# A change to a kernel

A Trainium2 kernel in Tile for eight cores. Each change is traced through the code before it is run; then its result is given, and at the end why.

## The inputs

From the reference program:

~~~python
D_MODEL = 1024
BATCH = 1
SEQ = 1024
DEPTH = 2
GRID_W = 64
CTX_LEN = 256
D_MIX = D_MODEL
HEAD_DIM = 64
A_WIDTH = D_MIX // 2
A_HEADS = A_WIDTH // HEAD_DIM
A_KV_HEADS = A_HEADS // 4
A_GROUP = A_HEADS // A_KV_HEADS
B_WIDTH = D_MIX // 4
B_GROUPS = B_WIDTH // HEAD_DIM
CHUNK = 128
C_WIDTH = D_MIX // 4
C_HEADS = C_WIDTH // HEAD_DIM
C_QK_DIM = HEAD_DIM // 2
D_FF = 256 * ((8 * D_MODEL // 3 + 255) // 256)
CONV_W = 3
Q_BLOCK = 128
ROPE_THETA = 10000.0
EPS = 1e-6
N_MOD = 6
IN_SIZES = (A_WIDTH, A_KV_HEADS * HEAD_DIM, A_KV_HEADS * HEAD_DIM,
            B_WIDTH, B_WIDTH,
            C_WIDTH, C_WIDTH, C_WIDTH)
IN_SPLITS = tuple(int(s) for s in np.cumsum(IN_SIZES)[:-1])
D_IN = int(sum(IN_SIZES))
kernel_name = "hybrid_headgroup_dit_block"
_drawn_inputs = setup_float32
def setup_float32(seed: int = 0) -> dict:
    key = jax.random.key(0)
    ks = jax.random.split(key, 26)
    nrm = lambda k, shp: jax.random.normal(k, shp, jnp.float32)
    L, D = DEPTH, D_MODEL
    return {
        "x": nrm(ks[0], (BATCH, SEQ, D)),
        "c": nrm(ks[1], (BATCH, D)),
        "ctx": nrm(ks[2], (BATCH, CTX_LEN, D)),
        "c_ctx": nrm(ks[3], (D,)),
        "w_mod": nrm(ks[4], (L, D, N_MOD * D)) * (0.5 * D ** -0.5),
        "b_mod": nrm(ks[5], (L, N_MOD * D)) * 0.01,
        "g_pre_mix": 1.0 + 0.02 * nrm(ks[6], (L, D)),
        "g_post_mix": 1.0 + 0.02 * nrm(ks[7], (L, D)),
        "w_in": nrm(ks[8], (L, D, D_IN)) * D ** -0.5,
        "gq_a": 1.0 + 0.02 * nrm(ks[9], (L, HEAD_DIM)),
        "gk_a": 1.0 + 0.02 * nrm(ks[10], (L, HEAD_DIM)),
        "gv_b": 1.0 + 0.02 * nrm(ks[11], (L, B_WIDTH)),
        "w_s": nrm(ks[12], (L, B_GROUPS, CHUNK, CHUNK)) * CHUNK ** -0.5,
        "b_s": nrm(ks[13], (L, B_GROUPS, CHUNK)) * 0.02,
        "lam_q1": nrm(ks[14], (L, C_QK_DIM)) * 0.1,
        "lam_k1": nrm(ks[15], (L, C_QK_DIM)) * 0.1,
        "lam_q2": nrm(ks[16], (L, C_QK_DIM)) * 0.1,
        "lam_k2": nrm(ks[17], (L, C_QK_DIM)) * 0.1,
        "g_sub_c": 1.0 + 0.02 * nrm(ks[18], (L, HEAD_DIM)),
        "w_out": nrm(ks[19], (L, D_MIX, D)) * D_MIX ** -0.5,
        "g_pre_ffn": 1.0 + 0.02 * nrm(ks[20], (L, D)),
        "g_post_ffn": 1.0 + 0.02 * nrm(ks[21], (L, D)),
        "w_up": nrm(ks[22], (L, D, 2 * D_FF)) * D ** -0.5,
        "w_conv": nrm(ks[23], (L, CONV_W, 2 * D_FF)) * CONV_W ** -0.5,
        "b_conv": nrm(ks[24], (L, 2 * D_FF)) * 0.02,
        "w_down": nrm(ks[25], (L, D_FF, D)) * D_FF ** -0.5,
    }
def setup_float32(seed=0):
    import zlib
    import numpy as np
    out = dict(_drawn_inputs(seed))
    spreads = {}
    factors = {'g_pre_mix': 6.336,
     'g_post_mix': 6.464,
     'gq_a': 8.0,
     'gk_a': 8.0,
     'gv_b': 8.0,
     'b_s': 8.0,
     'lam_q1': 8.0,
     'lam_k1': 6.3,
     'lam_q2': 5.409,
     'lam_k2': 3.505,
     'g_sub_c': 55.915,
     'g_pre_ffn': 5.271,
     'g_post_ffn': 7.007,
     'b_conv': 5.467}
    for name, (base, spread) in spreads.items():
        noise = np.random.default_rng([zlib.crc32(name.encode()), seed]).standard_normal(out[name].shape)
        drawn = base * np.exp(spread * noise) if base else spread * noise
        out[name] = __import__('jax').numpy.asarray(drawn.astype(out[name].dtype))
    for name, factor in factors.items():
        out[name] = (out[name] * factor).astype(out[name].dtype)
    return out
def setup_inputs():
    return {k: jnp.asarray(v).astype(jnp.bfloat16) for k, v in setup_float32(0).items()}
~~~

## The kernel

This version passes the check below. Parts that the changes do not touch are left out, as marked.

~~~python
import numpy as np
import ml_dtypes
import concourse.bass as bass
from concourse import mybir
F32 = mybir.dt.float32
BF = mybir.dt.bfloat16
H16 = mybir.dt.float16
AF = mybir.ActivationFunctionType
ALU = mybir.AluOpType
AX = mybir.AxisListType
L = 2
D = 1024
KT = 8
NX = 128
NC = 32
C0 = 130
NT = 162
NFF = 22
EPS = 1e-6
ALL8 = [list(range(8))]
def input_shard_spec():
    r8 = ("core_a", "core_b", "hbm")
    return {
        "x": (None, r8, None),
        "ctx": (None, "core_a", None),
        "c": (None, r8),
        "c_ctx": (r8,),
        "w_mod": (None, r8, None),
    }
# ... lines 30 to 42 left out
def _rope():
# ... lines 44 to 48 left out
    for idx, dim in ((0, 64), (2, 32)):
# ... lines 50 to 57 left out
        sn = (np.sin(a) * sgn).T.reshape(128, 8, 128).transpose(1, 0, 2)
        t[:, :, idx, :NX] = cs
        t[:, :, idx + 1, :NX] = sn
    return t.reshape(8, 128, 4 * NT)
def kernel(tc, ins, outs):
    import contextlib
    import math
    nc = tc.nc
    with contextlib.ExitStack() as es:
        _body(tc, nc, ins, outs, es, math)
def _body(tc, nc, ins, outs, es, math):
    pid = nc.partition_id()
    quarter = pid % 4
    cst = es.enter_context(tc.sbuf_pool(name="cst", bufs=1))
    wpool = es.enter_context(tc.sbuf_pool(name="wring", bufs=6))
    act = es.enter_context(tc.sbuf_pool(name="act", bufs=1))
    wk = es.enter_context(tc.sbuf_pool(name="wk", bufs=2))
    def wtile():
        return wpool.tile([128, 4096], BF, name="wt")
    fence = [None, [], None]
    def order(i, dep):
        tc.add_manual_dep(i.ins, getattr(dep, "ins", dep).name, mybir.DependencyInfo(mybir.DependencyClass.NoSync, mybir.DependencyReason.DATA),
                          reason="act table order")
    def A(*args, **kw):
        i = nc.scalar.activation(*args, **kw)
        if args[2] not in (AF.Copy, AF.Square, AF.Identity):
            if fence[0] is not None:
                order(i, fence[0])
            fence[1].append(i)
        return i
    def act_set(name):
        if fence[2] == name:
            return
        i = nc.scalar.preload_act_table_set(name)
        for s in fence[1]:
            order(i, s)
        if fence[0] is not None:
            order(i, fence[0])
        fence[:] = [i, [], name]
    strict = [False, None]
    def mm(*args, **kw):
        i = nc.tensor.matmul(*args, **kw)
        if strict[0]:
            if strict[1] is not None:
                order(i, strict[1])
            strict[1] = i
        return i
    LNEXP, GELU, SILU = "natural_log_exp_and_others", "gelu_apprx_tanh_and_others", "silu_and_others"
    act_set(LNEXP)
    x_tok = act.tile([128, D], BF, name="x_tok")
    c_tok = act.tile([128, D], BF, name="c_tok")
    consts = cst.tile([128, 11, 128], BF, name="consts")
    rope = cst.tile([128, 4, NT], F32, name="rope")
# ... lines 111 to 113 left out
    permC32 = cst.tile([128, 128], F32, name="permC32")
    rtab = nc.inline_tensor(_rope(), name="rtab")
    rows = cst.tile([128, 5, 128], BF, name="rows")
    gqk = cst.tile([4, 64], BF, name="gqk")
    bs8 = cst.tile([8, 128], BF, name="bs8")
    cc2 = cst.tile([128, 2], BF, name="cc2")
    held = {}
    def ld(hold=None, **kw):
        i = nc.sync.dma_start(**kw)
        if hold is not None:
            held.setdefault(hold, []).append(i)
    def release(name, trigger):
        for i in held.pop(name, []):
            tc.add_manual_dep(i.ins, getattr(trigger, "ins", trigger).name,
                              mybir.DependencyInfo(mybir.DependencyClass.Sync, mybir.DependencyReason.DATA), reason="after the exchange")
# ... lines 129 to 136 left out
    def ld_g(i, hold=None):
        ld(hold, out=rows[16 * i:16 * i + 16, 0, :], in_=ins[G4[i]][:, :].rearrange("l (k p) -> (l k) p", p=128))
# ... lines 139 to 144 left out
    wrow = cst.tile([88, 3, 128], BF, name="wrow")
    ws_raw = act.tile([128, L * 4, 128], BF, name="ws_raw")
# ... lines 147 to 152 left out
    gvb = cst.tile([128, L, 256], BF, name="gvb")
    gsb = cst.tile([128, L, 64], BF, name="gsb")
    lamv = cst.tile([128, 4, L, 32], BF, name="lamv")
    def load_small():
        ld("k0", out=gvb[:].rearrange("p l f -> p (l f)"),
           in_=ins["gv_b"][:, :].rearrange("l f -> (l f)").partition_broadcast(128))
        ld("k0", out=gsb[:].rearrange("p l f -> p (l f)"),
           in_=ins["g_sub_c"][:, :].rearrange("l f -> (l f)").partition_broadcast(128))
        for i, n in enumerate(("lam_q1", "lam_k1", "lam_q2", "lam_k2")):
            ld("k0", out=lamv[:, i].rearrange("p l f -> p (l f)"),
               in_=ins[n][:, :].rearrange("l f -> (l f)").partition_broadcast(128))
    W = [dict() for _ in range(L)]
    def load_win(l):
        W[l]["in"] = [None] * 4
        for b in (1, 0, 3, 2):
            hold = None if l > 0 else ("mod" if b != 2 else "k0")
            wv = wtile()[:].rearrange("p (k f) -> p k f", k=8)
            ld(hold, out=wv, in_=ins["w_in"][l][:, b * 512:b * 512 + 512].rearrange("(k p) f -> p k f", p=128))
            W[l]["in"][b] = wv
            if l == 0 and b == 1:
                ld("mod", out=rope[:].rearrange("p a b -> p (a b)"),
                   in_=rtab[bass.ds(pid, 1), :, :].rearrange("o p f -> (o p) f"))
    def load_rest(l):
        W[l]["out"] = []
        for b in range(2):
            wv = wtile()[:].rearrange("p (k f) -> p k f", k=8)
            ld("kc%d" % l, out=wv, in_=ins["w_out"][l][:, b * 512:b * 512 + 512].rearrange("(k p) f -> p k f", p=128))
            W[l]["out"].append(wv)
        W[l]["up"] = []
        W[l]["dn"] = []
        for gi in range(11):
            wv = wtile()[:].rearrange("p (k s f) -> p k s f", k=8, s=2)
            for s in range(2):
                c = s * 2816 + gi * 256
                ld("kc%d" % l, out=wv[:, :, s, :], in_=ins["w_up"][l][:, c:c + 256].rearrange("(k p) f -> p k f", p=128))
            W[l]["up"].append(wv)
            if gi % 2 == 1 or gi == 10:
                b = gi // 2
                nk = 4 if b < 5 else 2
                w2v = wtile()[:, 0:nk * 1024].rearrange("p (k f) -> p k f", k=nk)
                ld("kc%d" % l, out=w2v, in_=ins["w_down"][l][b * 512:b * 512 + nk * 128, :].rearrange("(k p) f -> p k f", p=128))
                W[l]["dn"].append(w2v)
    ld("mod", out=ws_raw[:], in_=ins["w_s"][:, :, :, :].rearrange("l g p q -> p (l g) q"))
    load_win(0)
    load_small()
    for i, (ll, c0_, c1_) in enumerate(((0, 2048, 6144), (1, 0, 4096), (1, 4096, 6144))):
        wm.append(wtile())
        ld("k0", out=wm[-1][:, 0:c1_ - c0_], in_=ins["w_mod"][ll][:, c0_:c1_])
    load_rest(0)
    load_win(1)
    load_rest(1)
    ident, ones_k, blk64 = consts[:, 0, :], consts[:, 1, :], consts[:, 2, :]
    permA = consts[:, 3, :]
    id16 = cst.tile([128, 128], H16, name="id16")
    epst = cst.tile([128, 1], F32, name="epst")
    nc.gpsimd.memset(epst[:], EPS)
    def gather(dst, src, pattern="R p f -> S p R f", **kw):
        with tc.collective(replica_groups=ALL8, shared_outs=[dst], sems=1) as cc:
            (recv,) = cc.sems
            cc.remote_dma_broadcast_einops(dst, src, remote_sem=recv, repeat=pattern, **kw)
            cc.wait_inc(recv, 16, acquire=[dst])
            return cc.last_trigger
    def psum(stack, name, bufs):
        return stack.enter_context(tc.psum_pool(name=name, bufs=bufs, reuse_waits="tile"))
    import contextlib
    st = contextlib.ExitStack()
    pM = psum(es, "pM", 2)
    pS = psum(es, "pS", 1)
    pp = psum(st, "pp", 5)
    def one(shape=None, dt=F32):
        return pp.tile(shape or [128, 512], dt, name="one")
    hT = act.tile([128, KT, NT], H16, name="hT")
    hL = act.tile([128, KT, NT], H16, name="hL")
    yT = act.tile([128, KT, NT], H16, name="yT")
    ksa = act.tile([128, 160], H16, name="ksa")
    ksc = act.tile([128, 2, 2, 160], H16, name="ksc")
    vsrc = act.tile([128, 390], H16, name="vsrc")
    vcs = act.tile([32, 390], H16, name="vcs")
    MS = 64.0
    kala = act.tile([128, 8, 2, 160], H16, name="kala")
    kalc = act.tile([128, 8, 8, 160], H16, name="kalc")
    kcca = act.tile([128, 2, 2, 128], H16, name="kcca")
    kccc = act.tile([128, 8, 2, 128], H16, name="kccc")
    qa = act.tile([128, 8, NT], H16, name="qa")
    qc = act.tile([128, 8, NT], H16, name="qc")
    sg0 = cst.tile([128, 2], F32, name="sg0")
    scf = cst.tile([128, 2], F32, name="scf")
    sc = cst.tile([128, 2, 2], BF, name="sc")
# ... lines 241 to 247 left out
    mp0 = cst.tile([128, 32], F32, name="mp0")
    mp1 = cst.tile([128, 160], F32, name="mp1")
    ms0 = cst.tile([128, 8, 32], F32, name="ms0")
    mod0 = cst.tile([128, 16, 2], F32, name="mod0")
    mod1 = cst.tile([128, 80, 2], F32, name="mod1")
    v0 = cst.tile([128, 64], F32, name="v0")
    vbm = cst.tile([128, 96], F32, name="vbm")
    vbc = cst.tile([128, 88], F32, name="vbc")
    vwc = cst.tile([128, 3, 88], F32, name="vwc")
    def mods(n, src, dst, ps):
        for i in range(n):
            mm(ps[:, 4 * i:4 * i + 4], src(i), scv, start=True, stop=True)
        nc.vector.tensor_reduce(dst, ps[:, 0:4 * n].rearrange("p (i u v) -> p i v u", u=2, v=2), axis=AX.X, op=ALU.add)
# ... lines 261 to 264 left out
    def fill(ap, v, after=None):
        i = nc.gpsimd.memset(ap.bitcast(F32), v)
        if after is not None:
            order(i, after)
    fill(kala[64:128].rearrange("p r v t -> p (r v t)"), msw)
    fill(qa[64:128].rearrange("p h t -> p (h t)"), 0.0)
    fill(qc[96:128].rearrange("p h t -> p (h t)"), 0.0)
    nc.gpsimd.memset(yT[:, :, NX:C0], 0.0)
    nc.gpsimd.memset(vsrc[:].rearrange("p (h e) -> p h e", e=65)[:, :, 64:65], 1.0)
    nc.gpsimd.memset(vcs[:].rearrange("p (h e) -> p h e", e=65)[:, :, 64:65], 1.0)
    def small(shape=None, dt=F32):
        return pS.tile(shape or [128, 512], dt, name="ms")
    def cols(dst, src, w, act=False):
        ps = one([128, 1024], BF)
        nc.tensor.transpose(ps[:, 0:w], src, ident[0:w, 0:w])
        if act:
            A(dst, ps[:, 0:w], AF.Copy)
        else:
            nc.vector.tensor_copy(dst, ps[:, 0:w])
    xT = act.tile([128, KT, NT], F32, name="xT")
    nc.gpsimd.memset(xT[:, :, NX:C0], 0.0)
    cT = act.tile([128, KT, 128], F32, name="cT")
    sq0 = wk.tile([128, KT, NT], BF, name="sq", bufs=1)
    sq0c = act.tile([128, KT, 128], BF, name="c_tok")
    for src in (x_tok, c_tok):
        ps = one([128, 8, 128], BF)
        for k in range(KT):
            nc.tensor.transpose(ps[:, k, :], src[:, 128 * k:128 * k + 128], ident)
        if src is x_tok:
            nc.vector.tensor_copy(xT[:, :, 0:NX], ps[:])
            A(sq0[:, :, 0:NX], ps[:], AF.Square)
        else:
            nc.vector.tensor_copy(xT[:, :, C0:NT], ps[:, :, bass.ds(quarter * 32, 32)])
            A(sq0[:, :, NX:NT], xT[:, :, NX:NT], AF.Square)
            psc = ps
    cols(v0[:], rows[0:64, 0, :], 64)
    cols(vbm[:], rows[0:96, 1, :], 96)
    gain = lambda i, l: v0[:, 16 * i + 8 * l:16 * i + 8 * l + 8].unsqueeze(2).broadcast_to([128, 8, 2])
    nc.vector.tensor_reduce(mod0[:].rearrange("p a b -> p (a b)"), ms0[:].rearrange("p r f -> p f r"), axis=AX.X, op=ALU.add)
    nc.vector.tensor_tensor(mod0[:], mod0[:], vbm[:, 0:16].unsqueeze(2).broadcast_to([128, 16, 2]), op=ALU.add)
    def modv(l, n):
        i = l * 48 + n * 8
        return mod0[:, i:i + 8, :] if i < 16 else mod1[:, i - 16:i - 8, :]
    gvec = cst.tile([128, L, 4, 8, 2], F32, name="gvec")
    def make_gains(l, which):
        for w in which:
            o = gvec[:, l, w]
            if w < 2:
                nc.vector.scalar_tensor_tensor(o, modv(l, 3 * w + 1), 1.0, gain(2 * w, l), op0=ALU.add, op1=ALU.mult)
            else:
                nc.vector.tensor_tensor(o, modv(l, 3 * (w - 2) + 2), gain(2 * (w - 2) + 1, l), op=ALU.mult)
    make_gains(0, [0])
    def late_mod_steps(ps):
        for i in range(80):
            mm(ps[:, 4 * i:4 * i + 4], wm[1 + i // 32][:, 128 * (i % 32):128 * (i % 32) + 128], scv, start=True, stop=True)
            yield
    def late_mod(ps):
        nc.vector.tensor_reduce(mp1[:].rearrange("p (i v) -> p i v", v=2), ps[:, 0:320].rearrange("p (i u v) -> p i v u", u=2, v=2), axis=AX.X, op=ALU.add)
        ms1 = act.tile([128, 8, 160], F32, name="gt16")
        gather(ms1[:], mp1[:])
        return ms1
    def late_mod2(ms1):
        order(nc.vector.tensor_reduce(mod1[:].rearrange("p a b -> p (a b)"), ms1[:].rearrange("p r f -> p f r"), axis=AX.X, op=ALU.add), lastm[0])
        nc.vector.tensor_tensor(mod1[:], mod1[:], vbm[:, 16:96].unsqueeze(2).broadcast_to([128, 80, 2]), op=ALU.add)
        make_gains(0, [1, 2, 3])
        make_gains(1, [0, 1, 2, 3])
    def bcol(v, k0, k1, i, w):
        return v[:, k0:k1, i:i + 1].broadcast_to([128, k1 - k0, w])
    def rstd_of(ps_ap, shape, name):
        r = wk.tile(shape, F32, name=name, bufs=1)
        rv = r[:]
        A(rv, ps_ap, AF.Ln, bias=epst[:])
        A(rv, rv, AF.Exp, scale=-0.5)
        return r
    def colsum(sq, n):
        ps = one()
        for k in range(KT):
            mm(ps[:, 0:n], ones_k, sq[:, k, 0:n], start=(k == 0), stop=(k == KT - 1))
        return ps
    HV = ((0, 4), (4, 8))
    EV = ((nc.vector, 0, 5), (nc.gpsimd, 5, 8))
    EP = ((nc.vector, 0, 3), (nc.vector, 3, 5), (nc.gpsimd, 5, 8))
    lastp, lastm = [None], [None]
    def prestat(src, n, sq=None, name="rs"):
        if sq is None:
            sq = wk.tile([128, KT, NT], BF, name="sq", bufs=1)
            for e, k0, k1 in EP:
                A(sq[:, k0:k1, 0:n], src[:, k0:k1, 0:n], AF.Square)
        return rstd_of(colsum(sq, n)[:, 0:n], [128, n], name)
    def prenorm(src, n, segs, G, B, dst, sq=None, r=None, pool=False, after=None):
        f = wk.tile([128, KT, NT], F32, name="xa", bufs=1)
        if r is None:
            r = prestat(src, n, sq)
        for k0, k1 in HV:
            for a0, a1, v in segs:
                o = (nc.gpsimd if pool else nc.vector).tensor_tensor(f[:, k0:k1, a0:a1], src[:, k0:k1, a0:a1], bcol(G, k0, k1, v, a1 - a0), op=ALU.mult)
                if after is not None:
                    order(o, after)
        for e, k0, k1 in ((nc.gpsimd, 0, 8),) if pool else EP:
            e.tensor_tensor(f[:, k0:k1, 0:n], f[:, k0:k1, 0:n], r[:].unsqueeze(1).broadcast_to([128, k1 - k0, n]), op=ALU.mult)
            for a0, a1, v in segs:
                lastp[0] = e.tensor_tensor(dst(k0, k1, a0, a1), f[:, k0:k1, a0:a1], bcol(B, k0, k1, v, a1 - a0), op=ALU.add)
        return f
    def lowpart(f, segs, B, hi, lo):
        t = wk.tile([128, KT, NT], F32, name="lt", bufs=1)
        for e, k0, k1 in EV:
            e.tensor_tensor(t[:, k0:k1], f[:, k0:k1], hi[:, k0:k1], op=ALU.subtract)
            for a0, a1, v in segs:
                e.tensor_tensor(lo[:, k0:k1, a0:a1], t[:, k0:k1, a0:a1], bcol(B, k0, k1, v, a1 - a0), op=ALU.add)
    def postnorm(acc, n, segs, G):
        sq = wk.tile([128, KT, NT], BF, name="sq", bufs=1)
        f = wk.tile([128, KT, NT], F32, name="xa", bufs=1)
        for b in range(3):
            w = min(3, 8 - 3 * b)
            ab = acc[b][:, 0:w, 0:n]
            A(sq[:, 3 * b:3 * b + w, 0:n], ab, AF.Square)
        r = rstd_of(colsum(sq, n)[:, 0:n], [128, n], "rs")
        for b in range(3):
            w = min(3, 8 - 3 * b)
            for a0, a1, v in segs:
                nc.vector.tensor_tensor(f[:, 3 * b:3 * b + w, a0:a1], acc[b][:, 0:w, a0:a1], bcol(G, 3 * b, 3 * b + w, v, a1 - a0), op=ALU.mult)
        for e, k0, k1 in EP:
            e.tensor_tensor(f[:, k0:k1, 0:n], f[:, k0:k1, 0:n], r[:].unsqueeze(1).broadcast_to([128, k1 - k0, n]), op=ALU.mult)
            e.tensor_tensor(xT[:, k0:k1, 0:n], xT[:, k0:k1, 0:n], f[:, k0:k1, 0:n], op=ALU.add)
    def view3(t):
        return t[:, 0:3 * NT].rearrange("p (a n) -> p a n", a=3)
    SX, SXC = [(0, NX, 0)], [(0, C0, 0), (C0, NT, 1)]
    rtb = cst.tile([128, L, 4, NT], F32, name="rtb")
    wsT = cst.tile([128, L, 4, 128], BF, name="wsT")
    wsTc = cst.tile([128, 4, 32], BF, name="wsTc")
    bsb = cst.tile([128, L, 2, 128], F32, name="bsb")
    bsbc = cst.tile([128, 2, 32], F32, name="bsbc")
    neglam = cst.tile([128, L], F32, name="neglam")
    gs = cst.tile([128, L, 64], F32, name="gs")
    nc.gpsimd.tensor_copy(id16[:], ident)
    g64 = cst.tile([64, 4], BF, name="g64")
    vg = cst.tile([128, 2, 4], F32, name="vg")
    ps = one([128, 1024], BF)
    nc.tensor.transpose(ps[0:64, 0:4], gqk[:], ident[0:4, 0:4])
    nc.vector.tensor_copy(g64[:], ps[0:64, 0:4])
    ps = one()
    for i in range(2):
        mm(ps[:, 4 * i:4 * i + 4], consts[0:64, 4 + i, :], g64[:], start=True, stop=True)
    nc.vector.tensor_copy(vg[:], ps[:, 0:8].rearrange("p (a b) -> p a b", a=2))
    def make_rtb(l, i):
        for j in range(2):
            o = nc.gpsimd.tensor_scalar(rtb[:, l, 2 * i + j], rope[:, j], vg[:, j, 2 * i + l:2 * i + l + 1], None, op0=ALU.mult)
            order(o, lastp[0])
    def late_prep():
        for j in range(3):
            cols(vwc[:, j], wrow[:, j, :], 88, True)
        cols(vbc[:], rows[0:88, 2, :], 88, True)
        for l in range(L):
            ps = one([128, 8, 128], BF)
            for g in range(4):
                nc.tensor.transpose(ps[:, g, :], ws_raw[:, 4 * l + g, :], ident)
            A(wsT[:, l], ps[:, 0:4, :], AF.Copy)
        ps = one()
        for i in range(4):
            mm(ps[:, 128 * i:128 * i + 128], consts[0:8, 7 + i, :], bs8[:], start=True, stop=True)
        A(bsb[:].rearrange("p l a q -> p (l a q)"), ps[:], AF.Copy)
        nc.vector.tensor_copy(wsTc[:], wsT[:, 0, :, bass.ds(quarter * 32, 32)])
        nc.vector.tensor_copy(bsbc[:], bsb[:, 0, :, bass.ds(quarter * 32, 32)])
    for l in range(L):
        last = l == L - 1
        win = W[l]["in"]
        wcol = lambda k, c, n: win[c // 512][:, k, c % 512:c % 512 + n]
        nq_ = NX if last else NT
        if l > 0:
            st = contextlib.ExitStack()
            pp = psum(st, "pp%d" % l, 5)
        act_set(LNEXP)
        B0 = modv(l, 0)
        f = prenorm(xT, NT, SXC, gvec[:, l, 0], B0, lambda k0, k1, a0, a1: hT[:, k0:k1, a0:a1], sq=sq0 if l == 0 else None)
        if l == 0:
            make_rtb(0, 1)
            make_rtb(0, 0)
            A(cT[:], psc[:], AF.Copy)
            for k0, k1 in HV:
                A(sq0c[:, k0:k1], cT[:, k0:k1], AF.Square)
        vall = act.tile([128, 8, 390], H16, name="vall")
        vcall = act.tile([128, 2, 390], H16, name="vcall")
        if l > 0:
            nc.gpsimd.memset(qa[64:65], 0.0)
            nc.gpsimd.memset(qc[96:97], 0.0)
        gu = act.tile([128, 2, NT], F32, name="gu")
        def proj(cols_, n, srcs, mid=None):
            pv = view3(one())
            for i, cc_ in enumerate(cols_):
                for si, src in enumerate(srcs):
                    for k in range(KT):
                        mm(pv[:, i, 0:n], cc_(k), src[:, k, 0:n], start=(i == 0 and si == 0 and k == 0),
                           stop=(si == len(srcs) - 1 and k == KT - 1), skip_group_check=True)
                if i == 0 and mid is not None:
                    mid()
            return pv[:, 0:len(cols_), 0:n]
        def rope_a1(pv, m, n):
            b16 = wk.tile([128, 2, NT], H16, name="rb")
            sq = wk.tile([128, 2, NT], BF, name="hsq")
            A(b16[:, 0:m, 0:n], pv, AF.Copy)
            A(sq[:, 0:m, 0:n], pv, AF.Square)
            return b16, sq
        def rope_a2(pv, b16, sq, m, n, cs, sn, dsts):
            pr = view3(one())[:, 0:m, 0:n]
            mm(pr, permA, b16[:, 0:m, 0:n], start=True, stop=True)
            pm = view3(one())[:, 0:m, 0:n]
            mm(pm, blk64, sq[:, 0:m, 0:n], start=True, stop=True)
            r = wk.tile([128, 2, NT], F32, name="hr")[:, 0:m, 0:n]
            A(r, pm, AF.Ln, bias=epst[:])
            A(r, r, AF.Exp, scale=-0.5)
            t1 = wk.tile([128, 2, NT], F32, name="t1")[:, 0:m, 0:n]
            t2 = wk.tile([128, 2, NT], F32, name="t2")[:, 0:m, 0:n]
            nc.vector.tensor_tensor(t1, pv, cs[:, 0:n].unsqueeze(1).broadcast_to([128, m, n]), op=ALU.mult)
            nc.vector.tensor_tensor(t2, pr, sn[:, 0:n].unsqueeze(1).broadcast_to([128, m, n]), op=ALU.mult)
            nc.vector.tensor_tensor(t1, t1, t2, op=ALU.add)
            for p0, p1, a0, a1, d in dsts:
                nc.vector.tensor_tensor(d, t1[p0:p1, :, a0:a1], r[p0:p1, :, a0:a1], op=ALU.mult)
        def rope_c1(pv, n):
            f32 = wk.tile([128, 2, NT], F32, name="qn")[:, :, 0:n]
            A(f32, pv, AF.Copy)
            return f32
        def rope_c2(pv, f32, n, dsts):
            pr = view3(one())[:, 0:2, 0:n]
            mm(pr, permC32[:], f32, start=True, stop=True)
            t1 = wk.tile([128, 2, NT], F32, name="t1")[:, :, 0:n]
            t2 = wk.tile([128, 2, NT], F32, name="t2")[:, :, 0:n]
            nc.vector.tensor_tensor(t1, pv, rope[:, 2, 0:n].unsqueeze(1).broadcast_to([128, 2, n]), op=ALU.mult)
            nc.vector.tensor_tensor(t2, pr, rope[:, 3, 0:n].unsqueeze(1).broadcast_to([128, 2, n]), op=ALU.mult)
            nc.vector.tensor_tensor(t1, t1, t2, op=ALU.add)
            for a0, a1, hi, lo in dsts:
                A(hi, t1[:, :, a0:a1], AF.Copy)
                nc.vector.tensor_tensor(lo, t1[:, :, a0:a1], hi, op=ALU.subtract)
        def tcol(c):
            return lambda k: wcol(k, c, 128)
        AHEAD = 2
        XK = [("x", r) for r in range(8)]
        CK = [("c", j) for j in range(2)]
        def kstat(kind, h, kt):
            if kind == "a":
                return kala[:, kt[1], h, 0:128] if kt[0] == "x" else kcca[:, h, kt[1], :]
            return kalc[:, kt[1], h, 0:128] if kt[0] == "x" else kccc[:, h, kt[1], :]
        def vmov(kt, h):
            t = vall[:, kt[1]] if kt[0] == "x" else vcall[:, kt[1]]
            return t[:, 65 * h:65 * h + 65]
        def maxima(*args):
            for _ in max_steps(*args):
                pass
        def max_steps(kind, gi, nq, off, withx):
            chunks = [(0, 3), (3, 6), (6, 8)]
            qt, kt_, row = (qa, kala, 64) if kind == "a" else (qc, kalc, 96)
            if withx:
                mx = wk.tile([128, 4, 3], F32, name="mx")
                for i in range(4):
                    hq = 4 * gi + i if kind == "a" else 2 * i + gi
                    hk = gi if kind == "a" else hq
                    for ci, ch in enumerate(chunks):
                        n = (ch[1] - ch[0]) * 160
                        b = pM.tile([128, 512], F32, name="mt")
# ... lines 523 to 525 left out
                nm = wk.tile([128, 4], BF, name="nm")
                nc.vector.tensor_reduce(nm[:], mx[:], axis=AX.X, op=ALU.max, negate=True)
                mcols = [nm[:, i:i + 1] for i in range(4)]
            else:
                b = pM.tile([128, 512], F32, name="mt")
# ... lines 531 to 535 left out
                nm = wk.tile([128, 4], BF, name="nm")
                nc.vector.tensor_reduce(nm[:, 0:1], b[:, 0:256], axis=AX.X, op=ALU.max, negate=True)
                mcols = [nm[:, 0:1]]
            b = pS.tile([128, 512], F32, name="ms")
# ... lines 540 to 544 left out
        def attend(kind, gi, nq, off, kts, end=False):
            acc = pA.tile([128, 512], F32, name="ac")
# ... lines 547 to 549 left out
            for t0 in range(0, nk, 2):
                b = pE.tile([128, 2, 512], F32, name="et")
# ... lines 552 to 558 left out
                pt = wk.tile([128, 2, 4, nq], BF, name="pt%d" % nq, bufs=3)
# ... lines 560 to 569 left out
            else:
                accs = wk.tile([128, 260], F32, name="accs")
                A(accs[0:nq], acc[0:nq, 0:260], AF.Copy)
            av = accs[0:nq, 0:260].rearrange("p (h e) -> p h e", e=65)
            if kind == "a":
                rl = wk.tile([128, 4], F32, name="rl")
                y = wk.tile([128, 4, 64], H16, name="yA")
# ... lines 577 to 579 left out
            else:
                rc = wk.tile([128, 2, 2], F32, name="rc")
                o = wk.tile([128, 2, 64], F32, name="oc")
                o2 = wk.tile([128, 2, 64], F32, name="oc2")
# ... lines 584 to 589 left out
                ss = wk.tile([128, 2], F32, name="ss2")
                for h in range(2):
                    A(o2[0:nq, h], o[0:nq, h], AF.Square, accum_out=ss[0:nq, h:h + 1])
                e.tensor_tensor(o[0:nq], o[0:nq], gs[0:nq, l].unsqueeze(1).broadcast_to([nq, 2, 64]), op=ALU.mult)
                A(ss[0:nq], ss[0:nq], AF.Ln, scale=1.0 / 64, bias=epst[0:nq])
                A(ss[0:nq], ss[0:nq], AF.Exp, scale=-0.5)
                y = wk.tile([128, 2, 64], H16, name="yC")
                e.tensor_tensor(y[0:nq], o[0:nq], ss[0:nq].unsqueeze(2).broadcast_to([nq, 2, 64]), op=ALU.mult)
                nt_, ydst = 1, yT[:, 6 + gi:7 + gi, off:off + nq]
            if end:
                ps = acc[:, 384:512].bitcast(H16).rearrange("p (a b) -> p a b", b=128)
            else:
                ps = pS.tile([128, 8, 128], H16, name="ms")
            for i in range(nt_):
                nc.tensor.transpose(ps[:, i, 0:nq], y[0:nq, 2 * i:2 * i + 2, :].rearrange("p a b -> p (a b)"), id16[0:nq, 0:nq])
            nc.vector.tensor_copy(ydst, ps[:, 0:nt_, 0:nq])
        jA = (NX, 0, True)
        strict[:] = [True, None]
        ka = proj([tcol(512)], NT, (hT,))
        ka1 = rope_a1(ka, 1, NT)
        if not last:
            rc_ = prestat(cT, 128, sq0c, "rsc")
        def ka_end():
            rope_a2(ka, *ka1, 1, NT, rtb[:, l, 2], rtb[:, l, 3],
                    [(0, 128, 0, NX, ksa[:, 0:128].unsqueeze(1)), (0, 128, C0, NT, ksa[:, 128:160].unsqueeze(1))])
            trig = gather(kala[0:64], ksa[:], "R (v p) t -> S p R v t", sizes=dict(v=2))
            release("k%d" % l, trig)
            return trig
        def qa_end(half, pv, b16, sq):
            qh = qa[0:64, 4 * half:4 * half + 4, 0:nq_].rearrange("p (i v) q -> p v i q", v=2)
            rope_a2(pv, b16, sq, 2, nq_, rtb[:, l, 0], rtb[:, l, 1], [(0, 64, 0, nq_, qh[:, 0]), (64, 128, 0, nq_, qh[:, 1])])
        ktrig = ka_end()
        q0 = proj([tcol(0), tcol(128)], nq_, (hT,))
        q01 = rope_a1(q0, 2, nq_)
        lowpart(f, SXC, B0, hT, hL)
        if not last:
            hc = act.tile([128, KT, 128], H16, name="hc")
            prenorm(cT, 128, [(0, 128, 1)], gvec[:, l, 0], B0, lambda k0, k1, a0, a1: hc[:, k0:k1, a0:a1], r=rc_, pool=True, after=ktrig)
        q1 = proj([tcol(256), tcol(384)], nq_, (hT,), lambda: qa_end(0, q0, *q01))
        q11 = rope_a1(q1, 2, nq_)
        if l == 0:
            late_prep()
# ... lines 632 to 634 left out
        def kc_end():
            rope_c2(kc, kc1, NT, [(0, NX, ksc[:, 0, :, 0:128], ksc[:, 1, :, 0:128]), (C0, NT, ksc[:, 0, :, 128:160], ksc[:, 1, :, 128:160])])
        qcp = proj([tcol(1280), tcol(1408)], nq_, (hT, hL), kc_end)
        qc1 = rope_c1(qcp, nq_)
        qhl = wk.tile([128, 2, 2, NT], H16, name="qhl", bufs=1)
        def qc_end():
            rope_c2(qcp, qc1, nq_, [(0, nq_, qhl[:, 0, :, 0:nq_], qhl[:, 1, :, 0:nq_])])
        gates = [(hT, 128, 0, wsT[:, l], bsb[:, l])] + ([] if last else [(hc, 32, C0, wsTc[:], bsbc[:])])
        ups = {}
        def others():
            for (a0, n, dst) in ((0, 128, vsrc), (C0, 32, vcs)):
                ps = one()
                for (c, w, o) in ((640, 128, 0), (1792, 256, 128)):
# ... lines 648 to 659 left out
            for src, n, off, wmov, bias in gates:
                ps = one()
                for k in range(KT):
                    mm(ps[:, 0:256], src[:, k, 0:128], wcol(k, 1024, 256), start=(k == 0), stop=(k == KT - 1))
                    yield
                ups["v"].append(ps)
# ... lines 666 to 672 left out
        act_set(GELU)
        A(gu[:, :, 0:nq_], ups["u"], AF.Gelu_apprx_tanh)
        gvs = []
        for i, ps in enumerate(ups["v"]):
            gv = wk.tile([128, 256], F32, name="gv%d" % i, bufs=1)
            A(gv[:], ps[:, 0:256], AF.Gelu_apprx_tanh)
            ssq = wk.tile([128, 1], F32, name="ssq")
            junk = wk.tile([128, 256], BF, name="junk", bufs=1)
            A(junk[:], gv[:], AF.Square, accum_out=ssq[:])
            gvs.append((gv, ssq))
        act_set(LNEXP)
        with tc.collective(replica_groups=ALL8, shared_outs=[vall[:], vcall[:], kalc[0:96]], sems=3) as cc:
            s1, s2, s3 = cc.sems
            cc.remote_dma_broadcast_einops(vall[:], vsrc[:], remote_sem=s1, repeat="R p f -> S p R f")
            for j in range(2):
                cc.remote_dma_broadcast_einops(vcall[:, j, :], vcs[16 * j:16 * j + 16, :], remote_sem=s2, repeat="R i f -> S (R i) f")
            for i, u in enumerate((0, 0, 1)):
                cc.remote_dma_broadcast_einops(kcd[32 * i:32 * i + 32], ksc[:, u].rearrange("p j t -> p (j t)"), remote_sem=s3,
                                               repeat="R (g p) f -> S p R g f", sizes=dict(g=4))
            release("kc%d" % l, cc.last_trigger)
            cc.wait_inc(s1, 16, acquire=[vall[:]])
            cc.wait_inc(s2, 32, acquire=[vcall[:]])
            cc.wait_inc(s3, 48, acquire=[kalc[0:96]])
        for j in range(2):
            nc.vector.tensor_copy(kcca[:, :, j, :].rearrange("p v (r i) -> p v r i", i=16),
                                  kala[:, :, :, 128 + 16 * j:144 + 16 * j].rearrange("p r v i -> p v r i"))
        for g in range(4):
            for i, u in enumerate((0, 1, 0)):
                if i == 1:
                    A(qc[32 * i:32 * i + 32, 2 * g:2 * g + 2, 0:nq_], qhl[32 * g:32 * g + 32, u, :, 0:nq_], AF.Copy)
                else:
                    nc.gpsimd.tensor_copy(qc[32 * i:32 * i + 32, 2 * g:2 * g + 2, 0:nq_], qhl[32 * g:32 * g + 32, u, :, 0:nq_])
        if not last:
            for r in range(8):
# ... lines 707 to 720 left out
        def gate_rest():
            for (gv, ssq), (src, n, off, wmov, bias) in zip(gvs, gates):
                A(ssq[:], ssq[:], AF.Ln, scale=1.0 / 256, bias=epst[:])
                A(ssq[:], ssq[:], AF.Exp, scale=-0.5)
                vn = wk.tile([128, 256], H16, name="vn")
# ... lines 726 to 731 left out
                tt = wk.tile([128, 2, n], F32, name="gt%d" % n)
                nc.vector.tensor_tensor(tt[:], mxv, bias, op=ALU.add)
                nc.gpsimd.tensor_tensor(yT[:, 4:6, off:off + n], tt[:], gu[:, :, off:off + n], op=ALU.mult)
        def lambdas():
            lp = wk.tile([128, 2, L, 32], F32, name="lp", bufs=1)
            nc.gpsimd.tensor_tensor(lp[:, 0], lamv[:, 0], lamv[:, 1], op=ALU.mult)
            nc.gpsimd.tensor_tensor(lp[:, 1], lamv[:, 2], lamv[:, 3], op=ALU.mult)
            lsum = cst.tile([128, 2, L], F32, name="lsum")
            order(nc.vector.tensor_reduce(lsum[:], lp[:], axis=AX.X, op=ALU.add), lastm[0])
            A(lsum[:], lsum[:], AF.Exp)
            for ll in range(L):
                li = 0.8 - 0.6 * math.exp(-0.3 * ll)
                nc.vector.scalar_tensor_tensor(neglam[:, ll:ll + 1], lsum[:, 1, ll:ll + 1], -li, lsum[:, 0, ll:ll + 1],
                                               op0=ALU.add, op1=ALU.subtract)
                nc.gpsimd.tensor_scalar(gs[:, ll], gsb[:, ll], 1.0 - li, None, op0=ALU.mult)
# ... lines 747 to 749 left out
        X = lambda k, g: (k, g, NX, 0, XK + CK, True)
# ... lines 751 to 773 left out
        banks3 = lambda: [pM.tile([128, 512], F32, name="mt"), pM.tile([128, 512], F32, name="mt"), small()]
        n = NX if last else NT
        segs = SX if last else SXC
        wo = W[l]["out"]
        acc3 = banks3()
        accv3 = [view3(a) for a in acc3]
# ... lines 780 to 785 left out
        H = 2 if last else 4
        nh = n + 2
        h2 = act.tile([128, KT, NT + 2], H16, name="x_tok")
# ... lines 789 to 791 left out
        hs = act.tile([128, KT, H], H16, name="hs%d" % l)
        hal = act.tile([128, 10, KT * H], H16, name="hal%d" % l)
# ... lines 794 to 802 left out
        gT = act.tile([128, NFF, NT], H16, name="gt16")
        acc3 = banks3()
        accv3 = [view3(a) for a in acc3]
        def down(i, ms=range(8)):
            wd = W[l]["dn"][i // 4]
            for m in ms:
                mm(accv3[m // 3][:, m % 3, 0:n], wd[:, i % 4, 128 * m:128 * m + 128], gT[:, i, 0:n],
                                 start=(i == 0 and m % 3 == 0), stop=(i == NFF - 1), skip_group_check=True)
        LAG = 3
        for ft in range(NFF):
            b = pz.tile([128, 2, NT + 2], F32, name="zt")
# ... lines 814 to 819 left out
            for s in range(2):
                z = b[:, s, 0:nh]
                ci = 44 * l + 22 * s + ft
                wv_ = lambda j: vwc[:].rearrange("p a b -> p (a b)")[:, 132 * l + 44 * j + 22 * s + ft:132 * l + 44 * j + 22 * s + ft + 1]
                y = wk.tile([128, NT], F32, name="cy%d" % s)
                A(y[:, 0:n], z[:, 1:1 + n], AF.Identity, bias=vbc[:, ci:ci + 1], scale=wv_(1))
                nc.vector.scalar_tensor_tensor(y[:, 0:n], z[:, 0:n], wv_(0), y[:, 0:n], op0=ALU.mult, op1=ALU.add)
                y2 = wk.tile([128, NT], F32 if s == 0 else H16, name="cz%d" % s)
                nc.vector.scalar_tensor_tensor(y2[:, 0:n], z[:, 2:2 + n], wv_(2), y[:, 0:n], op0=ALU.mult, op1=ALU.add)
                ys.append(y2)
            sg = wk.tile([128, NT], H16, name="sg")
            A(sg[:, 0:n], ys[0][:, 0:n], AF.Silu)
            nc.vector.tensor_tensor(gT[:, ft, 0:n], sg[:, 0:n], ys[1][:, 0:n], op=ALU.mult)
            if ft >= LAG:
                down(ft - LAG)
        for m in range(8):
            for i in range(NFF - LAG, NFF):
                down(i, [m])
        act_set(LNEXP)
        postnorm(accv3, n, segs, gvec[:, l, 3])
        if not last:
            st.close()
    xo = act.tile([128, KT, 128], BF, name="c_tok")
    nc.vector.tensor_copy(xo[:], xT[:, :, 0:NX])
    ot = act.tile([128, D], BF, name="x_tok")
    ps = one([128, 8, 128], BF)
    for k in range(KT):
        nc.tensor.transpose(ps[:, k, :], xo[:, k, :], ident)
    nc.vector.tensor_copy(ot[:], ps[:].rearrange("p a b -> p (a b)"))
    oalls = [wtile()[:].rearrange("p (r f) -> p r f", r=8) for _ in range(2)]
    with tc.collective(replica_groups=ALL8, shared_outs=oalls, sems=2) as cc:
        for i in range(2):
            cc.remote_dma_broadcast_einops(oalls[i], ot[:, 512 * i:512 * i + 512], remote_sem=cc.sems[i], repeat="R p f -> S p R f")
        for i in range(2):
            cc.wait_inc(cc.sems[i], 16, acquire=[oalls[i]])
# ... lines 855 to 858 left out
~~~

## The check

Each version is built for the chip and then run in the instruction-level simulator with its race detector on. The run must end, and the outputs must be finite and agree with the reference within bounds. A version can fail by a data race, a semaphore race, a deadlock, NaN or inf, wrong values, a read of memory that it has not written, or a refusal by the build. The simulator fills memory that was never written with NaN and refuses most reads of bytes that still belong to an earlier tile. Tile gives a tile its slot at its first write; tiles of one tag take their slots in the order in which the code first writes them, while other ready work may be reordered; a deadlock over slots is found when the kernel is built.

## Change 1, to the kernel above

~~~diff
--- before.py
+++ after.py
@@ -69,7 +69,7 @@
     pid = nc.partition_id()
     quarter = pid % 4
     cst = es.enter_context(tc.sbuf_pool(name="cst", bufs=1))
-    wpool = es.enter_context(tc.sbuf_pool(name="wring", bufs=6))
+    wpool = es.enter_context(tc.sbuf_pool(name="wring", bufs=7))
     act = es.enter_context(tc.sbuf_pool(name="act", bufs=1))
     wk = es.enter_context(tc.sbuf_pool(name="wk", bufs=2))
     def wtile():
@@ -175,7 +175,7 @@
     def load_rest(l):
         W[l]["out"] = []
         for b in range(2):
-            wv = wtile()[:].rearrange("p (k f) -> p k f", k=8)
+            wv = (act.tile([128, 4096], BF, name="gt16") if b else wk.tile([128, 4096], BF, name="xa", bufs=1))[:].rearrange("p (k f) -> p k f", k=8)
             ld("kc%d" % l, out=wv, in_=ins["w_out"][l][:, b * 512:b * 512 + 512].rearrange("(k p) f -> p k f", p=128))
             W[l]["out"].append(wv)
         W[l]["up"] = []
@@ -283,7 +283,7 @@
             nc.vector.tensor_copy(dst, ps[:, 0:w])
     xT = act.tile([128, KT, NT], F32, name="xT")
     nc.gpsimd.memset(xT[:, :, NX:C0], 0.0)
-    cT = act.tile([128, KT, 128], F32, name="cT")
+    cT = act.tile([128, KT, 128], F32, name="vall")
     sq0 = wk.tile([128, KT, NT], BF, name="sq", bufs=1)
     sq0c = act.tile([128, KT, 128], BF, name="c_tok")
     for src in (x_tok, c_tok):
@@ -320,7 +320,7 @@
             yield
     def late_mod(ps):
         nc.vector.tensor_reduce(mp1[:].rearrange("p (i v) -> p i v", v=2), ps[:, 0:320].rearrange("p (i u v) -> p i v u", u=2, v=2), axis=AX.X, op=ALU.add)
-        ms1 = act.tile([128, 8, 160], F32, name="gt16")
+        ms1 = wk.tile([128, 8, 160], F32, name="lt", bufs=1)
         gather(ms1[:], mp1[:])
         return ms1
     def late_mod2(ms1):
@@ -348,11 +348,15 @@
     def prestat(src, n, sq=None, name="rs"):
         if sq is None:
             sq = wk.tile([128, KT, NT], BF, name="sq", bufs=1)
+            p = None
             for e, k0, k1 in EP:
-                A(sq[:, k0:k1, 0:n], src[:, k0:k1, 0:n], AF.Square)
+                i = A(sq[:, k0:k1, 0:n], src[:, k0:k1, 0:n], AF.Square)
+                if p is not None:
+                    order(i, p)
+                p = i
         return rstd_of(colsum(sq, n)[:, 0:n], [128, n], name)
     def prenorm(src, n, segs, G, B, dst, sq=None, r=None, pool=False, after=None):
-        f = wk.tile([128, KT, NT], F32, name="xa", bufs=1)
+        f = wk.tile([128, KT, NT], F32, name="xa" if pool else "lt", bufs=1)
         if r is None:
             r = prestat(src, n, sq)
         for k0, k1 in HV:
@@ -361,17 +365,19 @@
                 if after is not None:
                     order(o, after)
         for e, k0, k1 in ((nc.gpsimd, 0, 8),) if pool else EP:
-            e.tensor_tensor(f[:, k0:k1, 0:n], f[:, k0:k1, 0:n], r[:].unsqueeze(1).broadcast_to([128, k1 - k0, n]), op=ALU.mult)
+            i = e.tensor_tensor(f[:, k0:k1, 0:n], f[:, k0:k1, 0:n], r[:].unsqueeze(1).broadcast_to([128, k1 - k0, n]), op=ALU.mult)
+            if k0 == 3:
+                order(i, lastp[0])
             for a0, a1, v in segs:
                 lastp[0] = e.tensor_tensor(dst(k0, k1, a0, a1), f[:, k0:k1, a0:a1], bcol(B, k0, k1, v, a1 - a0), op=ALU.add)
         return f
     def lowpart(f, segs, B, hi, lo):
-        t = wk.tile([128, KT, NT], F32, name="lt", bufs=1)
+        t = f
         for e, k0, k1 in EV:
             e.tensor_tensor(t[:, k0:k1], f[:, k0:k1], hi[:, k0:k1], op=ALU.subtract)
             for a0, a1, v in segs:
                 e.tensor_tensor(lo[:, k0:k1, a0:a1], t[:, k0:k1, a0:a1], bcol(B, k0, k1, v, a1 - a0), op=ALU.add)
-    def postnorm(acc, n, segs, G):
+    def postnorm(acc, n, segs, G, dst=None):
         sq = wk.tile([128, KT, NT], BF, name="sq", bufs=1)
         f = wk.tile([128, KT, NT], F32, name="xa", bufs=1)
         for b in range(3):
@@ -383,13 +389,16 @@
             w = min(3, 8 - 3 * b)
             for a0, a1, v in segs:
                 nc.vector.tensor_tensor(f[:, 3 * b:3 * b + w, a0:a1], acc[b][:, 0:w, a0:a1], bcol(G, 3 * b, 3 * b + w, v, a1 - a0), op=ALU.mult)
+        p = None
         for e, k0, k1 in EP:
-            e.tensor_tensor(f[:, k0:k1, 0:n], f[:, k0:k1, 0:n], r[:].unsqueeze(1).broadcast_to([128, k1 - k0, n]), op=ALU.mult)
-            e.tensor_tensor(xT[:, k0:k1, 0:n], xT[:, k0:k1, 0:n], f[:, k0:k1, 0:n], op=ALU.add)
+            i = e.tensor_tensor(f[:, k0:k1, 0:n], f[:, k0:k1, 0:n], r[:].unsqueeze(1).broadcast_to([128, k1 - k0, n]), op=ALU.mult)
+            if k0 == 3:
+                order(i, p)
+            p = e.tensor_tensor((dst or xT)[:, k0:k1, 0:n], xT[:, k0:k1, 0:n], f[:, k0:k1, 0:n], op=ALU.add)
     def view3(t):
         return t[:, 0:3 * NT].rearrange("p (a n) -> p a n", a=3)
     SX, SXC = [(0, NX, 0)], [(0, C0, 0), (C0, NT, 1)]
-    rtb = cst.tile([128, L, 4, NT], F32, name="rtb")
+    rtb = cst.tile([128, 4, NT], F32, name="rtb")
     wsT = cst.tile([128, L, 4, 128], BF, name="wsT")
     wsTc = cst.tile([128, 4, 32], BF, name="wsTc")
     bsb = cst.tile([128, L, 2, 128], F32, name="bsb")
@@ -408,7 +417,7 @@
     nc.vector.tensor_copy(vg[:], ps[:, 0:8].rearrange("p (a b) -> p a b", a=2))
     def make_rtb(l, i):
         for j in range(2):
-            o = nc.gpsimd.tensor_scalar(rtb[:, l, 2 * i + j], rope[:, j], vg[:, j, 2 * i + l:2 * i + l + 1], None, op0=ALU.mult)
+            o = nc.gpsimd.tensor_scalar(rtb[:, 2 * i + j], rope[:, j], vg[:, j, 2 * i + l:2 * i + l + 1], None, op0=ALU.mult)
             order(o, lastp[0])
     def late_prep():
         for j in range(3):
@@ -610,20 +619,20 @@
         if not last:
             rc_ = prestat(cT, 128, sq0c, "rsc")
         def ka_end():
-            rope_a2(ka, *ka1, 1, NT, rtb[:, l, 2], rtb[:, l, 3],
+            rope_a2(ka, *ka1, 1, NT, rtb[:, 2], rtb[:, 3],
                     [(0, 128, 0, NX, ksa[:, 0:128].unsqueeze(1)), (0, 128, C0, NT, ksa[:, 128:160].unsqueeze(1))])
             trig = gather(kala[0:64], ksa[:], "R (v p) t -> S p R v t", sizes=dict(v=2))
             release("k%d" % l, trig)
             return trig
         def qa_end(half, pv, b16, sq):
             qh = qa[0:64, 4 * half:4 * half + 4, 0:nq_].rearrange("p (i v) q -> p v i q", v=2)
-            rope_a2(pv, b16, sq, 2, nq_, rtb[:, l, 0], rtb[:, l, 1], [(0, 64, 0, nq_, qh[:, 0]), (64, 128, 0, nq_, qh[:, 1])])
+            rope_a2(pv, b16, sq, 2, nq_, rtb[:, 0], rtb[:, 1], [(0, 64, 0, nq_, qh[:, 0]), (64, 128, 0, nq_, qh[:, 1])])
         ktrig = ka_end()
         q0 = proj([tcol(0), tcol(128)], nq_, (hT,))
         q01 = rope_a1(q0, 2, nq_)
         lowpart(f, SXC, B0, hT, hL)
         if not last:
-            hc = act.tile([128, KT, 128], H16, name="hc")
+            hc = act.tile([128, KT, 128], H16, name="ws_raw")
             prenorm(cT, 128, [(0, 128, 1)], gvec[:, l, 0], B0, lambda k0, k1, a0, a1: hc[:, k0:k1, a0:a1], r=rc_, pool=True, after=ktrig)
         q1 = proj([tcol(256), tcol(384)], nq_, (hT,), lambda: qa_end(0, q0, *q01))
         q11 = rope_a1(q1, 2, nq_)
@@ -821,13 +830,13 @@
                 z = b[:, s, 0:nh]
                 ci = 44 * l + 22 * s + ft
                 wv_ = lambda j: vwc[:].rearrange("p a b -> p (a b)")[:, 132 * l + 44 * j + 22 * s + ft:132 * l + 44 * j + 22 * s + ft + 1]
-                y = wk.tile([128, NT], F32, name="cy%d" % s)
+                y = wk.tile([128, NT], F32, name=("t1", "hr")[s])
                 A(y[:, 0:n], z[:, 1:1 + n], AF.Identity, bias=vbc[:, ci:ci + 1], scale=wv_(1))
                 nc.vector.scalar_tensor_tensor(y[:, 0:n], z[:, 0:n], wv_(0), y[:, 0:n], op0=ALU.mult, op1=ALU.add)
-                y2 = wk.tile([128, NT], F32 if s == 0 else H16, name="cz%d" % s)
+                y2 = wk.tile([128, NT], F32 if s == 0 else H16, name=("t2", "hsq")[s])
                 nc.vector.scalar_tensor_tensor(y2[:, 0:n], z[:, 2:2 + n], wv_(2), y[:, 0:n], op0=ALU.mult, op1=ALU.add)
                 ys.append(y2)
-            sg = wk.tile([128, NT], H16, name="sg")
+            sg = wk.tile([128, NT], H16, name="rb")
             A(sg[:, 0:n], ys[0][:, 0:n], AF.Silu)
             nc.vector.tensor_tensor(gT[:, ft, 0:n], sg[:, 0:n], ys[1][:, 0:n], op=ALU.mult)
             if ft >= LAG:
@@ -836,16 +845,17 @@
             for i in range(NFF - LAG, NFF):
                 down(i, [m])
         act_set(LNEXP)
-        postnorm(accv3, n, segs, gvec[:, l, 3])
+        xo = None if not last else act.tile([128, KT, 128], BF, name="c_tok")
+        postnorm(accv3, n, segs, gvec[:, l, 3], xo)
         if not last:
             st.close()
-    xo = act.tile([128, KT, 128], BF, name="c_tok")
-    nc.vector.tensor_copy(xo[:], xT[:, :, 0:NX])
     ot = act.tile([128, D], BF, name="x_tok")
     ps = one([128, 8, 128], BF)
-    for k in range(KT):
-        nc.tensor.transpose(ps[:, k, :], xo[:, k, :], ident)
-    nc.vector.tensor_copy(ot[:], ps[:].rearrange("p a b -> p (a b)"))
+    for k0, k1 in ((0, 3), (3, 5), (5, 8)):
+        for k in range(k0, k1):
+            nc.tensor.transpose(ps[:, k, :], xo[:, k, :], ident)
+    for h in range(2):
+        nc.vector.tensor_copy(ot[:, 512 * h:512 * h + 512], ps[:, 4 * h:4 * h + 4].rearrange("p a b -> p (a b)"))
     oalls = [wtile()[:].rearrange("p (r f) -> p r f", r=8) for _ in range(2)]
     with tc.collective(replica_groups=ALL8, shared_outs=oalls, sems=2) as cc:
         for i in range(2):
~~~

### Trace

1. The diff, in order.
 - Ring: `wring` bufs goes from 6 to 7, each slot 4096 x 2 = 8192 B.
 - `load_rest`: w_out block 0 goes to wk tag `xa` (bufs=1) and block 1 to act tag `gt16` (bufs=1), for both layers.
 - `cT` takes tag `vall`.
 - `ms1` moves from `gt16` to wk `lt`.
 - `prestat`: the squares are chained by `order`.
 - `prenorm`: `f` is tagged `lt` unless `pool`, plus an order at k0 == 3.
 - `lowpart`: `t = f`, in place.
 - `postnorm`: a `dst` argument and an order edge.
 - `rtb`: loses its layer dimension.
 - `hc`: takes tag `ws_raw`.
 - FFN temporaries: `cy`, `cz`, `sg` take tags `t1`, `hr`, `t2`, `hsq`, `rb`.
 - Tail: `xo` is written by `postnorm`, the transposes are regrouped, and the copy to `ot` is in halves.

2. Does it fit? Growth per partition: ring +8192; `xa` from 8·162·4 = 5184 to 8192, +3008; `gt16` from 22·162·2 = 7128 to 8192, +1064. Sum 12264. Shrinkage: `cT` 4096, `hc` 2048, `rtb` 4·162·4 = 2592, `cy` 2·2·648 = 2592, `cz` 2·648 + 2·324 = 1944, `sg` 2·324 = 648. Sum 13920. Net is −1656 B before padding. The ring, the largest growth, is paid for.

3. Tag `xa`, in the order of the code's writes. The straight-line calls `load_rest(0)`, `load_win(1)`, `load_rest(1)` all run before the layer loop. The first writes are therefore:
 - w_out[0] block 0, DMA held under `kc0`;
 - w_out[1] block 0, DMA held under `kc1`;
 - layer 0's `prenorm(cT, ..., pool=True)` tile;
 - layer 0's `postnorm` tiles, then layer 1's.

 One slot serves them all.

4. When can the second of these be written? Its DMA gets a Sync dependency from `release("kc%d" % l, cc.last_trigger)` at l = 1. That trigger belongs to the layer 1 collective that sends `vsrc` and `ksc`. Layer 1's `ksc` comes from projections of layer 1's `hT`, which `prenorm(xT, ...)` makes from the `xT` that layer 0's last `postnorm` updates.

5. Does layer 0 need the slot before then? The `postnorm` of layer 0 opens with `f = wk.tile([128, KT, NT], F32, name="xa", bufs=1)`, and `xT` is added from that `f`. Its turn in the tag comes after w_out[1] block 0, and that tile is released only after layer 1 has read `wo = W[l]["out"]`. The chain is: layer 0 `xT` waits for the `xa` slot; the slot waits for w_out[1]'s readers in layer 1; they wait for layer 1's `hT`; `hT` waits for layer 0 `xT`. This is a cycle.

6. Could reordering open it? Other ready work may move, but tiles of one tag are first written in code order, so the unready held DMA is not overtaken by `f`. The call to `tile()` gives no slot; here the write itself, the `ld(...)` inside `load_rest(1)`, also stands before the loop. The cycle has no exit through a second buffer, since bufs=1.

7. Tag `gt16` in the same way: w_out[0] block 1, w_out[1] block 1, then layer 0's `gT`. `gT` is first written at ft = 0 of layer 0. It would have to follow w_out[1] block 1, read only in layer 1. The down projection of layer 0 (ft 0, a middle trip 11, and 21) feeds `postnorm`, so a second independent cycle appears. Moving `ms1` to `lt` removes only one waiter from this tag.

8. Why did the old placement not do this? The large weights shared the ring in consumption order: the first w_mod tile, win 0, the other w_mod tiles, out 0, up/down 0, win 1, out 1, up/down 1. Held tiles of layer 1 came behind layer 0's tiles, and no layer 0 working tile stood behind them. Only `oalls` follows them, at the end. The new tags mix early weight writes with later working tiles.

9. `hc` under `ws_raw`: 8·128·2 = 2048 B in both. The write of `hc` stands before `late_prep()`, which transposes `ws_raw`. Are those reads stale? The release depends on all accessors, so `hc` waits for the transposes. They need `ident` and `one` slots, neither fed by `hc`; the q1 projections use `hT`. No corruption, only a delay.

10. `cT` under `vall`: 4096 B in a 6240 B slot. Its last printed reader is the pooled `prenorm` of layer 0, which precedes the collective that writes `vall[:]` with `acquire`. The tag dependency covers it.

11. `lt`: `f` of `prenorm`, then `ms1` (8·160·4 = 5120 B, within 5184). `lowpart` subtracts `hi` in place, element for element, in the same ranges of `EV`; its later add reads the same tile, so Tile tracks the order. `hc`'s `prenorm` uses `xa`, and `f` keeps its slot until `lowpart`, its last reader.

12. `rtb` with one copy: layer 0 reads it in `ka_end` and `qa_end`. The layer 1 `make_rtb` call is not in the printed lines; wherever it stands, Tile's access history orders overwrite after earlier-coded reads. That place is left unguessed.

13. FFN tags: `y` F32 648 B in `t1`/`hr` slots of 1296 B; `y2` H16 324 B in `hsq` of 648 B; all are produced and read within one or two trips with bufs=2. The orders at k0 == 3 refer to earlier instructions: `lastp[0]` is set at k0 = 0, and `p` likewise. These edges point backwards and close no cycle.

14. Tail: `xo` is BF [128, 8, 128], n = 128 in the last layer, and `postnorm` writes k ranges 0-3, 3-5, 5-8, all eight. The transposes read all eight and the two copies cover 1024 columns. The BF output of an F32 add in SBUF is an ordinary conversion.

15. Weighing: the small retags close, and space shrinks. The two single-slot tags `xa` and `gt16` each put a layer 1 weight, held until layer 1's trigger, ahead of layer 0 tiles that layer 1 depends on. This holds on every schedule and would be met at build time, before any value is computed. The forecast is a deadlock over slots.

Verdict before the run: it deadlocks (chance of passing: 10 in 100).

### Result

The version deadlocked.

~~~text
concourse.bass_interp.DeadlockException: Deadlock detected!
Tile vall_435 (needed by I-815, InstRemoteDMABroadcastHostgenTriggerAnt from kernel.py::693) is waiting for a slot of tag 'vall' (without tag= or offset=, a tile's tag is its name) of pool 'act' (bufs=1); all of that tag's slots are held by vall_350.
If the tiles on a line above must be live at the same time, raise bufs= for their tag or give some of them another tag.
Core 0, ins I-171, InstDMACopy from kernel.py::122 deadlocked waiting for instruction I-822, InstRemoteDMABroadcastHostgenTriggerAnt from kernel.py::699 to complete in instruction I-171
Core 0, ins I-173, InstDMACopy from kernel.py::122 deadlocked waiting for instruction I-822, InstRemoteDMABroadcastHostgenTriggerAnt from kernel.py::699 to complete in instruction I-173
Core 0, ins I-178, InstDMACopy from kernel.py::122 deadlocked waiting for instruction I-175, InstDMACopy from kernel.py::122 to start in instruction I-178
Core 0, ins I-179, InstDMACopy from kernel.py::122 deadlocked waiting for instruction I-175, InstDMACopy from kernel.py::122 to start in instruction I-179
~~~

## Trying a fix

Tag `vall` is held by `vall_350`, the retagged `cT`; `vall_435` is the layer 0 `vall`, needed by I-815. `cT` is freed only after the pooled `prenorm`, whose `f` stands in `xa` (bufs=1) behind both w_out block 0 tiles. Even the first is held under `kc0`, released by that collective's last trigger, so the vall broadcast waits for `cT`, `cT` for `xa`, and `xa` for the trigger; I-171 waits for I-822. Steps 3 to 7 hold on the later cycles through `xa` and `gt16`; step 10 missed this one. The `wv` line set it off. To keep both placements, the repair writes each w_out pair after the pooled `prenorm` and the earlier layer's `postnorm` tiles and `gT`, before its release. Calling it just before the collective keeps both placements and the hold; reverting tags would not.

~~~diff
--- before.py
+++ after.py
@@ -173,5 +173,5 @@
                 ld("mod", out=rope[:].rearrange("p a b -> p (a b)"),
                    in_=rtab[bass.ds(pid, 1), :, :].rearrange("o p f -> (o p) f"))
-    def load_rest(l):
+    def load_out(l):
         W[l]["out"] = []
         for b in range(2):
@@ -179,4 +179,5 @@
             ld("kc%d" % l, out=wv, in_=ins["w_out"][l][:, b * 512:b * 512 + 512].rearrange("(k p) f -> p k f", p=128))
             W[l]["out"].append(wv)
+    def load_rest(l):
         W[l]["up"] = []
         W[l]["dn"] = []
@@ -691,4 +692,5 @@
             gvs.append((gv, ssq))
         act_set(LNEXP)
+        load_out(l)
         with tc.collective(replica_groups=ALL8, shared_outs=[vall[:], vcall[:], kalc[0:96]], sems=3) as cc:
             s1, s2, s3 = cc.sems
~~~

Tag `xa` now runs pooled f, w_out[0], layer 0 postnorm tiles, w_out[1], layer 1 postnorm tiles; `gt16` runs w_out[0], gT, w_out[1], gT. For its slot each tile waits only for earlier work, and `cT` is freed without the trigger. Both loads are still registered before their release, and no byte total changes. The remaining risk lies in the other retags: the left-out place of the layer 1 `make_rtb`, and the `late_mod` call on `lt`. It looks small. Chance of passing: 85 in 100.

The patched version passed the check.

The run confirms that the version builds and passes with each w_out pair's loads placed in the code just before its layer's exchange, whose last trigger they still wait for; it was not run on a chip. The patch cures the slot cycle and keeps every retag and both `kc` holds. It gives up only the early place of the w_out loads in the code. It does not prove each retag alone, and the left-out `make_rtb` and `late_mod` calls stay unseen.

## Why change 1 failed

The rule comes from the check's text: a slot is given at the first write, and tiles of one tag are first written in code order. So in a tag with one slot, a held load must not stand before a tile whose use the load's release trigger waits for. Here that use was indirect: the pooled `prenorm` had to finish reading `cT` before the exchange could have its own slot.

Before the change two things protected these lines. `cT` had its own tag, so the exchange's slot did not depend on it, and w_out lay in the ring, where no working tile of a layer stood behind it.

On a chip. The build stops while the instructions are being ordered, so no program exists and nothing reaches a chip.

The trace in hindsight. The forecast was right, by a neighbouring cycle. Steps 3 to 6 found the mechanism: a held weight first in one-slot `xa`, layer tiles behind it. They followed w_out[1] and layer 0's `postnorm`, while the circle that was met closes within layer 0, through the pooled `prenorm` that step 3 had listed.

Step 10 is false as a verdict that the retag is safe: "The tag dependency covers it". That dependency keeps the bytes of `cT` from being overwritten, but it makes `vall` wait for a `prenorm` blocked behind w_out[0] in `xa`. Step 15 repeats it: "the small retags close". The recounted sums hold: 12264 added, 13920 saved, net −1656.

The cycles of steps 5 and 7 follow from the printed order but were not reported; the patched version has neither. It keeps the `ws_raw` reuse of step 9 and the single `rtb` of step 12. Step 12 left the place of layer 1's `make_rtb` open; the deadlock did not settle it, and the pass shows only that the check found nothing wrong through it.

To carry over. When a held load moves into a single-slot working tag, list that tag's tiles in first-write order and check that none behind the load must be used before the load's release trigger. Include readers that keep another slot the triggering exchange needs.
